# A change to a kernel

A Trainium2 kernel in raw Bass. Each change is traced through the code before it is run; then its result is given, and at the end why.

## The inputs

From the reference program:

~~~python
D_MODEL = 1024
BATCH = 1
SEQ = 512
DEPTH = 1
HEAD_DIM = 64
N_HEADS = D_MODEL // HEAD_DIM
N_HEADS_A = N_HEADS // 2
N_HEADS_B = N_HEADS - N_HEADS_A
DILATED_CONFIGS = ((128, 1), (512, 4), (2048, 16))
BLOCK = 128
KV_RANK = D_MODEL // 8
IDX_HEADS = 8
IDX_DIM = 64
IDX_SCALE = (IDX_HEADS * IDX_DIM) ** -0.5
TOPK_MAX = 256
D_FF = -(-8 * D_MODEL // (3 * 256)) * 256
EPS = 1e-6
SPLITS = (N_HEADS_A * HEAD_DIM, N_HEADS_A * HEAD_DIM, N_HEADS_A * HEAD_DIM,
          N_HEADS_B * HEAD_DIM, KV_RANK,
          IDX_HEADS * IDX_DIM, IDX_DIM, IDX_HEADS)
D_IN = sum(SPLITS)
D_MIX = 2 * D_MODEL
D_CONV = D_MIX // 2
D_LRU = D_MIX - D_CONV
CONV_GROUPS = 8
LRU_HEADS = 8
LRU_HEAD_DIM = D_LRU // LRU_HEADS
CONV_KERNEL = 31
SHORT_CONV = 4
LRU_C = 8.0
D_IN_2 = 3 * D_CONV + 2 * D_LRU
_drawn_inputs = setup_inputs
def setup_inputs(seed=0):
    out = dict(first_inputs(seed))
    for name, value in second_inputs(seed + 1).items():
        if name != "x":
            out[name + "_2"] = value
    return out
def setup_inputs(seed=0):
    import zlib
    import numpy as np
    out = dict(_drawn_inputs(seed))
    spreads = {}
    factors = {'b_ada': 3.321,
     'g_attn': 3.475,
     'kv_norm_g': 8.0,
     'g_ffn': 8.0,
     'dw_b_2': 6.475,
     'cln_g_2': 3.789,
     'cln_b_2': 8.0,
     'pw2_b_2': 7.011,
     'br_2': 46.048,
     'bi_2': 8.0}
    for name, (base, spread) in spreads.items():
        noise = np.random.default_rng([zlib.crc32(name.encode()), seed]).standard_normal(out[name].shape)
        drawn = base * np.exp(spread * noise) if base else spread * noise
        out[name] = __import__('jax').numpy.asarray(drawn.astype(out[name].dtype))
    for name, factor in factors.items():
        out[name] = (out[name] * factor).astype(out[name].dtype)
    return out
~~~

## The kernel

This version passes the check below. Parts that the changes do not touch are left out, as marked.

~~~python
from contextlib import ExitStack
import concourse.bass as bass
from concourse import mybir
F32 = mybir.dt.float32
F32R = mybir.dt.float32r
ALU = mybir.AluOpType
ACT = mybir.ActivationFunctionType
P = 128
T = 512
TT = T // P
D = 1024
KD = D // P
D_FF = 2816
KF = D_FF // P
HD = 64
NH = 8
TOPK = 128
EPS = 1e-6
BIG = 1.0e30
NCOL = 256
CONV = 31
SHORT = 4
PADV, PADL = CONV - 1, SHORT - 1
QSCALE = -(HD ** -0.5)
IDX_SCALE = (8 * 64) ** -0.5
W_IN_COLS = [2304, 2048, 2560, 1536, 1792, 0, 256, 512, 768, 1024, 1280]
N_IN = len(W_IN_COLS)
C_OUT = N_IN
# ... lines 29 to 31 left out
C_LRU = C_IN2 + 20
# ... lines 33 to 36 left out
ADA_FIRST, ADA_ATT, ADA_OUT, ADA_LOOP, ADA_DOWN = 8, 16, 20, 24, 35
ADA_EARLY = 3
ADA_AFTER = {5: 1, 6: 2, 8: 1, 9: 1, 10: 1, 11: 1, 12: 1}
ADA_PAIRS = ((0, 4), (1, 5), (2, 6), (3, 7))
ADA_PE = [c for pair in ADA_PAIRS for c in pair]
ADA_BUF = [0, 2, 5, 7, 1, 4, 6, 8] + [n % 4 for n in range(ADA_ATT - ADA_FIRST)] + [0, 2, 3, 9]
ADA_LATE = [ADA_DOWN] + list(range(ADA_OUT, ADA_LOOP))
N_PAIRS = NH
# ... lines 45 to 52 stand in the diff
def through(v):
    return 2 * v + 2
def pair_at(tick, late):
    g, i = divmod(tick - late, TT)
    return [g] if i == TT - 1 and 0 <= g < N_PAIRS else []
PAIRS = [(i, g) for i in range(1, TT) for g in range(NH // 2)]
FIRST_LOGITS = 6
ADA_STEPS = 2
# ... lines 61 to 64 left out
ADA_ORD = {c: n for n, c in enumerate(list(range(ADA_FIRST, ADA_OUT)) + list(range(ADA_LOOP, ADA_DOWN)) + ADA_LATE)}
ADA_DVE = ADA_ORD[ADA_LOOP]
ADA_ACC = [o % 4 if o < ADA_ORD[ADA_ATT] else o % 2 for o in range(ADA_DVE)]
# ... lines 68 to 94 left out
def build(nc, a, out):
    with ExitStack() as ctx:
        offset = [nc.sbuf_base + (-nc.sbuf_base) % 64]
        def fixed(name, shape, dt=F32, at=None):
            n = 4
            for s in shape[1:]:
                n *= s
            if at is None:
                at = offset[0]
                offset[0] += (n + 63) // 64 * 64
                assert offset[0] <= nc.sbuf_usable_end, (name, offset[0])
            return nc.alloc_sbuf_tensor_at(name, shape, dt, offset=at), at
# ... lines 107 to 114 left out
        tmp = [fixed(f"tmp{b}", [P, T])[0] for b in range(4)]
# ... lines 116 to 118 left out
        vcol, _ = fixed("vcol", [P, 512])
        mod, _ = fixed("mod", [P, 72])
# ... lines 121 to 125 left out
        wi_sb, _ = fixed("wi_sb", [P, TT, 8])
        negmax, at_negmax = fixed("negmax", [P, 64])
        gains2, _ = fixed("shifted_gains", [P, 2, KD], at=at_negmax)
        cols, _ = fixed("norm_columns", [P, 8, TT], at=at_negmax)
        fourths, _ = fixed("fourths", [P, 1], at=at_negmax + 192)
        expsum, _ = fixed("expsum", [P, 64])
        expinv, at_expinv = fixed("expinv", [P, 64])
        nothing, _ = fixed("nothing", [P, 8], at=at_expinv)
# ... lines 134 to 137 left out
        causal, _ = fixed("causal_sb", [P, 2, P])
        ada_bufs = [fixed("ada_stage0", [P, KD, NCOL])[0]]
        ada1, at_stage1 = fixed("ada_stage1", [P, KD, NCOL])
        ada_bufs.append(ada1)
        ada_acc = [fixed(f"ada_acc{b}", [P, 2, NCOL])[0] for b in range(2)]
        qaT, at_qa = fixed("qaT", [P, 4, T])
        kaT, at_ka = fixed("kaT", [P, 4, T])
        va, at_va = fixed("va", [P, TT, T])
        qbT, at_qb = fixed("qbT", [P, 4, T])
        x_nat, _ = fixed("x_nat", [P, TT, D], at=at_qa)
        at_score = offset[0]
        score = [None] + [fixed(f"score{i}", [P, P * (i + 1)])[0] for i in range(1, TT)]
        work = [None] + [fixed(f"work{i}", [P, P * (i + 1)])[0] for i in range(1, TT)]
        probs = tmp[2:4] + [fixed(f"probs{b}", [P, T], at=at_score + 2048 * b)[0] for b in range(2)]
        top8 = [None] + [fixed(f"top8_{i}", [P, 8])[0] for i in range(1, TT)]
        qiT, at_qi = fixed("qiT", [P, 4, T])
        kbT, _ = fixed("kbT", [P, 4, T], at=at_hi + 4 * 4 * T)
        vb, _ = fixed("vb", [P, 4, TT, P], at=at_lo + 4 * 4 * T)
        spread_sums = rstd
        kiT, at_ki = fixed("kiT", [P, T])
        ckv, at_ckv = fixed("ckv", [P, TT, P])
        ckvT, _ = fixed("ckvT", [P, T])
# ... lines 160 to 166 stand in the diff
        table = [fixed(f"table{b}", [P, T])[0] for b in range(2)]
        table += [fixed(f"table{b + 2}", [P, T], at=at_stage1 + 4096 + 2048 * b)[0] for b in range(2)]
        kvg, _ = fixed("kvg", [P, P])
        for b, at in enumerate((at_va, at_ka, at_qb, at_qi, at_score, at_ki, at_pairT, at_qa), start=2):
            ada_bufs.append(fixed(f"ada_stage{b}", [P, KD, NCOL], at=at)[0])
        ada_stage = [ada_bufs[b] for b in ADA_BUF]
        x_sq, _ = fixed("x_squared", [P, TT, D], at=at_lo)
        ada_row = [ada_acc[o % 2][:, o // 2 % 2, :] for o in range(4)]
        wiT, _ = fixed("wiT", [P, T], at=at_comb[0])
        vrow, _ = fixed("vrow", [P, 4, P], at=at_wuv)
# ... lines 177 to 198 left out
        psum = ctx.enter_context(nc.psum_tensor("bank", [P, 8, 512], F32))
        bank = [psum[:, b, :] for b in range(8)]
# ... lines 201 to 216 left out
        s_wused = sem("w_used")
# ... lines 218 to 226 left out
        s_adamm = sem("ada_acc_used")
        s_mod = sem("mod_ready")
# ... lines 229 to 257 left out
        s_acc = sem("in_acc_ready")
        s_free = sem("in_acc_free")
# ... lines 260 to 263 left out
        s_ckvT = sem("ckvT_ready")
        s_wiT = sem("indexer_weights_turned")
        s_wi = sem("indexer_weights_ready")
        s_lg = sem("logits_ready")
        s_relu = sem("relu_ready")
        s_score = sem("score_added")
        s_top = sem("topk_step")
# ... lines 271 to 273 left out
        s_s = sem("scores_ready")
        s_min = sem("min_ready")
        s_exp = sem("exp_ready")
        s_inv = sem("expinv_ready")
        s_t = sem("probs_turned")
        s_pt = sem("probsT_ready")
        s_pv = sem("pv_done")
        s_kp = sem("head_keys_projected")
        s_kb = sem("head_keys_copied")
# ... lines 283 to 348 left out
        def _(sp):
# ... lines 350 to 358 left out
            def ada_dma(c):
                if ada_use(c) > 1:
                    last = max(o for o in range(c) if ADA_BUF[o] == ADA_BUF[c])
# ... lines 362 to 452 left out
            for s in range(2 * TT):
                half, t = divmod(s, TT)
                cols = slice(half * D // 2, (half + 1) * D // 2)
# ... lines 456 to 459 left out
        def _(pool):
            def lo(n, b):
# ... lines 462 to 493 left out
            for p in range(NH // 2):
# ... lines 495 to 497 left out
                for i in range(TT):
                    for m in range(2):
                        s, n = 2 * (TT * p + i) + m, P * (i + 1)
                        if s == 0:
                            pool.wait_ge(s_top, TOP_STEPS)
                        if s >= 4:
                            pool.wait_ge(s_min, 2 * N_A + s - 3)
                        t = table[(NH + 2 * p + m) % 4][:, T - n:T]
                        held = causal[:, 0, :] if i == 0 else work[i][:]
                        nc.gpsimd.tensor_tensor(comb[s % 4][:, 0:n], t, held, ALU.add).then_inc(s_comb, 1)
# ... lines 508 to 517 left out
            for p in range(KD // 2):
# ... lines 519 to 523 left out
                lo(n, n % 2)
# ... lines 525 to 528 left out
                if p < KD // 2 - 1:
                    lo(n + 1, (n + 1) % 2)
            lo_loop(first_y + KD - 1, C_END)
        @block.tensor
        def _(pe):
            def chunk_ready(n):
# ... lines 535 to 546 stand in the diff
                    mm = pe.matmul(dst, wl, rhs_hi(k), start=False, stop=(last and k == n_k - 1))
                return mm
            def abreast(tiles, j, ks=range(KD)):
                for k in ks:
                    normed_parts(j, k)
                    for dst, b, cols, ready in tiles:
                        wh, wl = w_hi[b][:, k, cols], w_lo[b][:, k, cols]
                        pe.matmul(dst, wh, act_hi[:, k, :], start=(k == 0), stop=False)
                        pe.matmul(dst, wh, act_lo[:, k, :], start=False, stop=False)
                        mm = pe.matmul(dst, wl, act_hi[:, k, :], start=False, stop=(k == KD - 1))
                        if k == KD - 1:
                            mm.then_inc(ready, 1)
            def tile_tokens(dst, b, cols, t, wait=None):
                ts = slice(t * P, (t + 1) * P)
                for k in range(KD):
                    if wait:
                        wait(k)
# ... lines 564 to 676 left out
            hi = lambda k: act_hi[:, k, :]
            lo = lambda k: act_lo[:, k, :]
            t_acc = [0]
            def acc_bank():
                t = t_acc[0]
                if t in (6, 7):
                    pe.wait_ge(s_free, t - 5)
                elif t >= 8:
# ... lines 685 to 690 stand in the diff
                    return
                p, (i, g) = pairs.pop(0)
                if p == 0:
                    pe.wait_ge(s_free, 7)
                elif p == 1:
                    pe.wait_ge(s_ckvn, 1)
                    pe.wait_ge(s_wi, 1)
                else:
                    pe.wait_ge(s_score, 2 * (p - 1))
                n = P * (i + 1)
                for m in range(2):
                    half = slice(HD * m, HD * m + HD)
                    mm = pe.matmul(bank[logit_banks(p)[m]][:, 0:n], qiT[half, g, i * P:(i + 1) * P], kiT[half, 0:n],
                                   start=True, stop=True)
                mm.then_inc(s_lg, 1)
# ... lines 706 to 710 left out
            for n in range(N_IN):
# ... lines 712 to 716 left out
                if n == 0:
                    chunk_ready(1)
                    dst = [acc_bank()[:] for _ in range(4)]
                    for j in range(len(ADA_PAIRS)):
                        if j + 1 < len(ADA_PAIRS):
                            ada_pair(j + 1)
                        first = [(dst[0], 0, slice(0, P), s_acc), (dst[1], 0, slice(P, 2 * P), s_wused)]
                        second = [(dst[2], 1, slice(P, 2 * P), s_acc), (dst[3], 1, slice(0, P), s_wused)]
                        for tiles in ((first + second,) if j + 1 < len(ADA_PAIRS) else (first, second)):
                            abreast(tiles, 0, (2 * j, 2 * j + 1))
                elif n == 1:
                    pass
# ... lines 729 to 734 stand in the diff
                else:
# ... lines 736 to 756 stand in the diff
                            pe.wait_ge(s_score, 2 * len(PAIRS) - 2)
                            for t in range(TT):
# ... lines 759 to 770 stand in the diff
                if kb >= 2:
                    pe.wait_ge(s_vb, kb - 1)
                else:
# ... lines 774 to 796 stand in the diff
                        mm = pe.transpose(bank[TURN_BANK[m]][:, kb * P:(kb + 1) * P], probs[s % 4][:, kb * P:(kb + 1) * P], ident[:])
                    mm.then_inc(s_t, 1)
            def spread_inverse(g):
                pe.wait_ge(s_inv, g + 1)
                if g >= 1:
                    pe.wait_ge(s_mlo, g)
                else:
                    pe.wait_ge(s_vb, TT)
                for i in range(TT):
                    for m in range(2):
                        c = 2 * (TT * g + i) + m
                        mm = pe.matmul(bank[PAIR_BANK[(g + 1) % 2]][HD * m:HD * m + HD, i * P:(i + 1) * P],
                                       expinv[:, c:c + 1].to_broadcast([P, HD]), ident[:], start=True, stop=True)
                mm.then_inc(s_rsum, 1)
            def weigh(v):
                g, i = UNITS[v]
                qs = slice(i * P, (i + 1) * P)
                pe.wait_ge(s_pt, through(v))
                if v == 0:
                    pe.wait_ge(s_vb, TT - 1)
                elif i == 0:
                    pe.wait_ge(s_rcopy, g)
                o = bank[PAIR_BANK[g % 2]]
                for kb in range(i + 1):
# ... lines 821 to 831 stand in the diff
                pe.matmul(dst, w_hi[b][:, k, cols], act_hi[:, k, :], start=(k == 0), stop=False)
                pe.matmul(dst, w_hi[b][:, k, cols], act_lo[:, k, :], start=False, stop=False)
                mm = pe.matmul(dst, w_lo[b][:, k, cols], act_hi[:, k, :], start=False, stop=(k == KD - 1))
                if k == KD - 1:
                    mm.then_inc((s_racc, s_wused)[t], 1)
            first_steps = {N_U - 1: [(0, 0), (1, 0)], N_U: [(2, 0), (3, 0)], N_U + 1: [(4, 0), (5, 0), (0, 1), (1, 1)],
# ... lines 838 to 861 stand in the diff
                if t % 2 == 0:
                    pe.wait_ge(s_lo, n + 1)
                if t >= 4:
                    pe.wait_ge(s_res, t - 3)
                tile(bank[OUT_BANK[t % 4]][:], n % 2, slice((t % 2) * P, (t % 2 + 1) * P), KD, hi, lo).then_inc((s_racc, s_wused)[t % 2], 1)
                while ada_at[0] < ADA_OUT and ADA_ITEMS * (ada_at[0] - ADA_ATT + 1) <= ADA_TILE * t:
# ... lines 868 to 871 left out
            def gu_modulations(j):
# ... lines 873 to 876 left out
                mm.then_inc(s_adamm, 1)
# ... lines 878 to 886 left out
            tile(bank[3][:], b1, high, KD, hi, lo).then_inc(s_wused, 1)
            gu_modulations(0)
            with pe.Fori(1, KF // 2) as j:
                for q in range(2):
                    b = (C_GU + q) % 2
                    pe.wait_ge(s_lo, j * 2 + (C_GU + q + 1))
                    for m in range(2):
                        pe.wait_ge((s_silu, s_up)[q], j * 2 + (1 + m))
                        tile(bank[2 * q + m][:], b, slice(m * P, (m + 1) * P), KD, hi, lo).then_inc((s_guacc, s_wused)[m], 1)
                gu_modulations(j)
            for m2 in range(KD // 2):
                for g, (k0, kn) in enumerate(((0, 8), (8, 8), (16, 6))):
                    n = C_DOWN + 3 * m2 + g
                    pe.wait_ge(s_lo, n + 1)
                    for m in range(2):
# ... lines 902 to 908 left out
                        mm = tile(bank[t % 4][:], n % 2, slice(m * P, (m + 1) * P), kn,
                                  lambda k, k0=k0: ff_hi[:, k0 + k, :], lambda k, k0=k0: ff_lo[:, k0 + k, :],
                                  first=(g == 0), last=(g == 2))
# ... lines 912 to 957 left out
            def residual_tile(n0, t, rhs_hi, rhs_lo, free, ready):
# ... lines 959 to 962 left out
                tile(bank[t % 4][:], n % 2, slice((t % 2) * P, (t % 2 + 1) * P), KD, rhs_hi, rhs_lo,
                     wait=ready if t == 0 else None).then_inc((s_racc, s_wused)[t % 2], 1)
            lru_done = [0]
            def lru_steps(count):
                for _ in range(count):
                    t, k = divmod(lru_done[0], KD)
                    n, cols = C_LRU + t // 2, slice((t % 2) * P, (t % 2 + 1) * P)
# ... lines 970 to 998 left out
            with pe.Fori(0, 2) as j:
                for q in range(2):
                    b = (C_PW2 + q) % 2
                    pe.wait_ge(s_lo, j * 2 + (C_PW2 + q + 1))
                    for m in range(2):
                        pe.wait_ge(s_res, 3 * KD - 3 + 2 * q + m)
                        pe.wait_ge(s_yc, j * 4 + (2 * q + m + 1))
                        tile(bank[2 * q + m][:], b, slice(m * P, (m + 1) * P), KD,
                             lambda k: ln_hi[:, k, :], lambda k: ln_lo[:, k, :],
                             wait=(lambda k: pe.wait_ge(s_lnlo, k + 1)) if (q, m) == (0, 0) else None).then_inc((s_pacc, s_wused)[m], 1)
# ... lines 1009 to 1033 left out
        def _(act):
            def hi_part(n, b, half):
                act.wait_ge(s_stage[b], half * 16 + 16)
                if not isinstance(n, int) or n >= 2:
                    act.wait_ge(s_wused, n - 1)
                nc.scalar.activation(w_hi[b][:], w_stage[b][:], ACT.Copy).then_inc(s_hi, 1)
# ... lines 1040 to 1057 left out
            def squares(ready, src=None, gains=False, between=None, behind=None):
# ... lines 1059 to 1061 left out
                for k in range(KD):
                    ready(k)
                    if gains:
                        if 2 <= k < KD - 1:
                            act.wait_ge(s_gsqused, k - 1)
                        dst = tmp[2] if k == 0 else tmp[3] if k == KD - 1 else bank[6]
# ... lines 1068 to 1070 left out
                    dst = rstd if k == 0 else tmp[1] if k == KD - 1 else bank[square_bank(k)]
# ... lines 1072 to 1074 left out
                if gains:
                    act.wait_ge(s_gcol, 1)
                    nc.scalar.activation(cols[:, 6, :], bank[7][:, 0:TT], ACT.Sqrt, bias=eps[:, 1:2], scale=1.0 / D).then_inc(s_sdg, 1)
# ... lines 1078 to 1080 left out
                nc.scalar.activation(cols[:, 4, :], bank[0 if gains else 6][:, 0:TT], ACT.Sqrt, bias=eps[:, 0:1], scale=1.0 / D).then_inc(s_sd, 1)
            splits = [0]
            def act_hi_parts(shift, banks):
                j = splits[0]
                splits[0] += 1
                for k in range(KD):
                    act.wait_ge(s_u, KD * j + k + 1)
                    nc.scalar.activation(act_hi[:, k, :], bank[banks[k % 2]][:], ACT.Identity, bias=modc(shift + k)).then_inc(s_ahi, 1)
# ... lines 1089 to 1091 left out
            for j in range(len(ADA_PAIRS)):
                for o in (2 * j, 2 * j + 1):
# ... lines 1094 to 1096 left out
                    nc.scalar.activation(ada_row[o % 4], bank[5 + o % 2][:, 0:NCOL], ACT.Copy).then_inc(s_rowsb, 1)
                act.wait_ge(s_mod1, 2 * j + 2)
                for k in (2 * j, 2 * j + 1):
                    act.wait_ge(s_u, k + 1)
                    nc.scalar.activation(act_hi[:, k, :], tmp[k % 2][:], ACT.Identity, bias=modc(SH1 + k)).then_inc(s_ahi, 1)
            tiles = [0]
            firsts = [0]
            def arrived(n, last):
                if last:
                    act.wait_ge(s_wused, n + 1)
                else:
                    firsts[0] += 1
                    act.wait_ge(s_acc, firsts[0])
            def take(n, last, dst, src, scale=1.0):
                t = tiles[0]
                arrived(n, last)
# ... lines 1113 to 1118 stand in the diff
                if not pairs:
                    return
                p, (i, g) = pairs.pop(0)
                b, n = logit_banks(p)[0], P * (i + 1)
                act.wait_ge(s_lg, p + 1)
                nc.scalar.activation(psum[:, b:b + 2, 0:n], psum[:, b:b + 2, 0:n], ACT.Relu).then_inc(s_relu, 1)
            for n in range(N_IN):
                if n == 0:
                    act.wait_ge(s_stage[0], 32)
                    act.wait_ge(s_wused, 1)
                    nc.scalar.activation(w_hi[0][:, :, 0:P], w_stage[0][:, :, 0:P], ACT.Copy).then_inc(s_halfhi, 1)
                    nc.scalar.activation(w_hi[0][:, :, P:NCOL], w_stage[0][:, :, P:NCOL], ACT.Copy).then_inc(s_hi, 1)
                    take(n, False, qiT[:, 1, :], whole).then_inc(s_free, 1)
                    take(n, True, qiT[:, 2, :], whole).then_inc(s_free, 1)
                elif n == 1:
                    take(n, False, qiT[:, 0, :], whole).then_inc(s_free, 1)
                    take(n, True, ckvT[:], whole).then_inc(s_free, 1)
                elif n == 2:
                    take(n, False, qiT[:, 3, :], whole).then_inc(s_free, 1)
                    act.wait_ge(s_ckvt, 1)
                    nc.scalar.activation(ckv[:].rearrange("p t r -> p (t r)"), bank[2][:], ACT.Copy).then_inc(s_ckvn, 1)
                    t = tiles[0]
                    arrived(n, True)
                    nc.scalar.activation(kiT[0:HD, :], bank[in_bank(t)][0:HD, :], ACT.Copy)
# ... lines 1143 to 1167 stand in the diff
                if n == 4:
                    act.wait_ge(s_ckv, TT)
                    nc.scalar.activation(ckv_ss[:, 1, :], ckv_ss[:, 0, :], ACT.Sqrt, bias=eps[:, 0:1], scale=1.0 / P).then_inc(s_ckvsd, 1)
                if n == 6:
# ... lines 1172 to 1203 stand in the diff
                if n + 2 < C_END:
                    hi_part(n + 2, n % 2, (n + 2) // 2)
            def out_tile(k):
                if k % 2 and k < KD - 1:
                    after(C_OUT + k // 2)
                act.wait_ge(s_res, k + 1)
            squares(out_tile)
            after(C_OUT + 3)
            act.wait_ge(s_mod, 3)
# ... lines 1213 to 1215 left out
            with act.Fori(0, KF // 2) as j:
                for q in range(2):
                    for m in range(2):
                        if q == 0:
                            act.wait_ge((s_guacc, s_wused)[m], j * 2 + (1, C_GU + 1)[m])
                            act.wait_ge(s_up, j * 2 + (1 + m))
                            nc.scalar.activation(tmp[m][:], bank[m][:], ACT.Silu).then_inc(s_silu, 1)
# ... lines 1223 to 1226 left out
            nc.scalar.activation(lam_t[:, 1, :], lam_t[:, 0, :], ACT.Exp, scale=-1.0).then_inc(s_lama, 1)
# ... lines 1228 to 1236 left out
            nc.scalar.activation(gains2[:, 1, :], gains2[:, 0, :], ACT.Sqrt, bias=eps[:, 0:1]).then_inc(s_gains, 1)
# ... lines 1238 to 1281 left out
            for slot in range(KD, C_LRU - C_IN2):
                n = C_IN2 + slot
                dst, func, lead = ((l_pad, ACT.Copy, PADL), (lgate, ACT.Silu, 0), (cgate, ACT.Silu, 0))[(slot - KD) // 4]
# ... lines 1285 to 1331 left out
            for half in range(2):
                for t in range(1, TT, 2):
                    act.wait_ge(s_ot, TT * half + t + 1)
                    nc.scalar.activation(o_nat[:, t, half * 512:(half + 1) * 512], bank[TAIL_BANK[half][t]][:], ACT.Copy,
                                         scale=cols[:, 5, t:t + 1]).then_inc(s_on, 1)
        @block.vector
        def _(dve):
# ... lines 1339 to 1356 left out
            def ada_step(c, t):
# ... lines 1358 to 1368 left out
                if t == KD - 2 and late is None:
                    last = [q for q in range(o) if ADA_ACC[q] == ADA_ACC[o]]
# ... lines 1371 to 1442 left out
            for j in range(len(ADA_PAIRS)):
# ... lines 1444 to 1455 left out
                for k in (2 * j, 2 * j + 1):
                    dve.wait_ge(s_ahi, k + 1)
                    V.scalar_tensor_tensor(act_lo[:, k, :], tmp[k % 2][:], modc(SH1 + k),
                                           act_hi[:, k, :].bitcast(F32), ALU.add, ALU.subtract).then_inc(s_alo, 1)
# ... lines 1460 to 1465 left out
            V.memset(nothing[:, 5:6], 0.0).then_inc(s_mod, 2)
            ada_done = [0]
            def ada_more(count, chunks):
                for _ in range(count):
                    c, t = divmod(ada_done[0], ADA_ITEMS)
                    if c < len(chunks):
                        ada_step(chunks[c], t)
                        ada_done[0] += 1
            def score_sum(p, m):
                i, g = PAIRS[p]
                h, n, s = 2 * g + m, P * (i + 1), 2 * p + m
                src, w = bank[logit_banks(p)[m]][:, 0:n], wi_sb[:, i, h:h + 1]
                dve.wait_ge(s_relu, p + 1)
                if h == 0:
                    V.tensor_scalar(score[i][:], src, w, None, ALU.mult).then_inc(s_score, 1)
                else:
                    dve.wait_ge(s_score, s)
                    V.scalar_tensor_tensor(score[i][:], src, w, score[i][:], ALU.mult, ALU.add).then_inc(s_score, 1)
            window = list(range(ADA_FIRST, ADA_ATT))
            ada_more(ADA_EARLY * ADA_ITEMS, window)
            dve.wait_ge(s_ckvn, 1)
            for t in range(TT):
                V.tensor_tensor_reduce(tmp[2][:, t * P:(t + 1) * P], ckv[:, t, :], ckv[:, t, :], 1.0, 0.0,
                                       ALU.mult, ALU.add, ckv_ss[:, 0, t:t + 1]).then_inc(s_ckv, 1)
            dve.wait_ge(s_wi, 1)
# ... lines 1491 to 1497 stand in the diff
                    dve.wait_ge(s_ckv, TT + 1)
                    dve.wait_ge(s_const, 16 * NCONST)
                    for t in range(TT):
# ... lines 1501 to 1532 stand in the diff
                    dve.wait_ge(s_exp, s - 1)
                V.tensor_tensor_reduce(tmp[s % 2][:, 0:n], bank[SCORE_BANK[s // 2 % 2][s % 2]][:, 0:n], t, 1.0, 3.0e38,
                                       ALU.add, ALU.min, negmax[:, s:s + 1]).then_inc(s_min, 1)
            def least_of(v):
                g, i = UNITS[v]
                n = P * (i + 1)
                for m in range(2):
                    s, h = 2 * v + m, 2 * g + m
                    if v < N_A:
                        dve.wait_ge(s_tab, h + 1)
                        least(s, n, table[h % 4][:, T - n:T])
# ... lines 1544 to 1549 stand in the diff
            def invert_sums(g):
# ... lines 1551 to 1559 stand in the diff
                V.tensor_tensor(o[:], o[:], spread_sums[:], ALU.mult).then_inc(s_tok, 1)
# ... lines 1561 to 1577 stand in the diff
            def residual(n0, gain, groups=1, gained=False, banks=range(4), between=0, chunks=()):
                r0 = added[0]
                added[0] += KD
                for k in range(KD + 1):
                    ada_more(between, chunks)
                    if k >= 1:
                        add_squares(k - 1, gained)
                    if k < KD:
                        dve.wait_ge(*((s_wused, n0 + groups * (k // 2 + 1)) if k % 2 else (s_racc, (r0 + k) // 2 + 1)))
                        V.scalar_tensor_tensor(xT[:, k, :], bank[banks[k % 4]][:], gain(k), xT[:, k, :], ALU.mult, ALU.add).then_inc(s_res, 1)
            def residual_2(n0, r0, t):
                dve.wait_ge(*((s_wused, n0 + t // 2 + 1) if t % 2 else (s_racc, (r0 + t) // 2 + 1)))
                V.scalar_tensor_tensor(xT[:, t, :], bank[t % 4][:], scale1[:, 3, t:t + 1], xT[:, t, :],
                                       ALU.mult, ALU.add).then_inc(s_res, 1)
            ada_done[0] = 0
            residual(C_OUT, lambda k: modc(GA1 + k), banks=OUT_BANK, between=ADA_TILE, chunks=list(range(ADA_ATT, ADA_OUT)))
            dve.wait_ge(s_adamm, ADA_DVE)
            ms = slice(2 * ADA_ATT, 2 * ADA_OUT)
            V.tensor_tensor(mod[:, ms], bank[7][:, ms], vcol[:, ms], ALU.add).then_inc(s_mod, 1)
            dve.wait_ge(s_mod, 4)
# ... lines 1598 to 1600 left out
            dve.wait_ge(s_mod, 5)
# ... lines 1602 to 1606 left out
            with dve.Fori(0, KF // 2) as j:
                dve.wait_ge(s_adaloop, j * 16 + 16)
                dve.wait_ge(s_adamm, j + ADA_DVE)
# ... lines 1610 to 1806 left out
TOP_STEPS = 3 + (TOPK // 8) * 6 + 6
LAM_STEPS = 12
N_IN_TILES = 22
# ... lines 1810 to 1834 left out
        elif name not in ("c", "c_2", "kv_norm_g"):
# ... lines 1836 to 1852 left out
~~~

## The check

Each version is built for the chip and then run in the instruction-level simulator with its race detector on. The run must end, and the outputs must be finite and agree with the reference within bounds. A version can fail by a data race, a semaphore race, a deadlock, NaN or inf, wrong values, a read of memory that it has not written, or a refusal by the build. The simulator fills memory that was never written with NaN and refuses most reads of bytes that still belong to an earlier tile. The race detector takes semaphore waits and drains, with what follows from them, as order. Queue order serves between TensorE's matmuls and transposes, except in the row-tile case below; on another engine it does not order a compute instruction's write after an earlier compute instruction's read, whatever the distance. It also counts as data races, when nothing orders them, two engines on one PSUM bank and 32-partition quadrant, reads included; two matmuls from different row tiles of one tiling mode into one bank and quadrant; and two Pool instructions in which different Q7 cores both read or both write the same 16 partitions, the cores being counted from each operand's start partition. A wait on an engine's compute instruction covers its earlier compute instructions. Most reads of SBUF or PSUM bytes last written under another tensor's name are refused, padding included.

## Change 1, to the kernel above

~~~diff
--- before.py
+++ after.py
@@ -45,8 +45,8 @@
 UNITS = [(g, i) for g in range(N_PAIRS) for i in range(TT)]
 N_A = NH // 2 * TT
 N_U = len(UNITS)
-TURN_LAG, WEIGH_LAG = 1, 2
-SCORE_BANK = ((0, 3), (4, 5))
+TURN_LAG, WEIGH_LAG = 1, 3
+SCORE_BANK = ((4, 5), (0, 3))
 TURN_BANK = (6, 7)
 PAIR_BANK = (2, 1)
 OUT_BANK = (0, 3, 2, 1)
@@ -160,7 +160,8 @@
         wuk, _ = fixed("wuk", [P, 4, P])
         wuv, at_wuv = fixed("wuv", [P, NH, HD])
         pairT0, at_pairT = fixed("pairT0", [P, 2, TT, P])
-        pairT = [pairT0, fixed("pairT1", [P, 2, TT, P], at=at_stage1)[0]]
+        pairT = [pairT0, fixed("pairT1", [P, 2, TT, P], at=at_stage1)[0],
+                 fixed("pairT2", [P, 2, TT, P], at=at_ckv)[0]]
         ada_acc += [fixed(f"ada_acc{b + 2}", [P, 2, NCOL], at=at_pairT + 2048 * b)[0] for b in range(2)]
         comb, at_comb = map(list, zip(*[fixed(f"comb{b}", [P, T]) for b in range(2)]))
         comb += [fixed(f"comb{b + 2}", [P, T], at=at_qi + 2048 * b)[0] for b in range(2)]
@@ -535,12 +536,10 @@
                 pe.wait_ge(s_lo, n + 1)
             def normed_parts(j, k):
                 pe.wait_ge(s_alo, KD * j + k + 1)
-            def tile(dst, b, cols, n_k, rhs_hi, rhs_lo, first=True, last=True, wait=None, halfway=None):
+            def tile(dst, b, cols, n_k, rhs_hi, rhs_lo, first=True, last=True, wait=None):
                 for k in range(n_k):
                     if wait:
                         wait(k)
-                    if halfway and k == n_k // 2:
-                        halfway()
                     wh, wl = w_hi[b][:, k, cols], w_lo[b][:, k, cols]
                     pe.matmul(dst, wh, rhs_hi(k), start=(first and k == 0), stop=False)
                     pe.matmul(dst, wh, rhs_lo(k), start=False, stop=False)
@@ -685,6 +684,20 @@
                     pe.wait_ge(s_free, t - 1 + (t - 2 >= 5))
                 t_acc[0] += 1
                 return bank[in_bank(t)]
+            def scores(v):
+                g, i = UNITS[v]
+                n = P * (i + 1)
+                qs = slice(i * P, (i + 1) * P)
+                q, k, p = (qaT, kaT, g) if v < N_A else (qbT, kbT, g - NH // 2)
+                if v >= 2:
+                    pe.wait_ge(s_min, through(v - 2))
+                if v == 1:
+                    pe.wait_ge(s_free, N_IN_TILES)
+                if v == N_A:
+                    pe.wait_ge(s_kb, NH // 2)
+                for m in range(2):
+                    half = slice(HD * m, HD * m + HD)
+                    pe.matmul(bank[SCORE_BANK[v % 2][m]][:, 0:n], q[half, p, qs], k[half, p, 0:n], start=True, stop=True).then_inc(s_s, 1)
             pairs = list(enumerate(PAIRS))
             def logits():
                 if not pairs:
@@ -729,6 +742,11 @@
                 elif n >= 9:
                     for tp in range(2):
                         dst = acc_bank()
+                        if (n, tp) == (N_IN - 1, 1):
+                            pe.wait_ge(s_free, N_IN_TILES - 3)
+                            pe.wait_ge(s_score, 2 * len(PAIRS))
+                            pe.wait_ge(s_ckvT, 1)
+                            scores(0)
                         for t in (2 * tp, 2 * tp + 1):
                             mm = tile_tokens(dst[:, (t % 2) * NCOL:(t % 2 + 1) * NCOL], b, slice(0, NCOL), t)
                         mm.then_inc((s_acc, s_wused)[tp], 1)
@@ -736,21 +754,21 @@
                     for m in range(2):
                         if (n, m) == (2, 1):
                             chunk_ready(n)
-                        tile(acc_bank()[:], b, slice(m * P, (m + 1) * P), KD, hi, lo,
-                             halfway=logits if n >= 3 else None).then_inc((s_acc, s_wused)[m], 1)
+                        tile(acc_bank()[:], b, slice(m * P, (m + 1) * P), KD, hi, lo).then_inc((s_acc, s_wused)[m], 1)
                         ada_next(ADA_AFTER.get(t_acc[0] - 1, 0))
                         if (n, m) == (2, 0):
                             pe.wait_ge(s_free, 4)
                             for t in range(TT):
                                 mm = pe.transpose(bank[2][:, t * P:(t + 1) * P], ckvT[:, t * P:(t + 1) * P], ident[:])
                             mm.then_inc(s_ckvt, 1)
-                        if (n, m) == (2, 1):
+                        if (n, m) == (3, 0):
                             pe.wait_ge(s_free, 7)
                             for t in range(TT):
                                 mm = pe.transpose(bank[3][:, t * 8:(t + 1) * 8], wiT[HD:HD + 8, t * P:(t + 1) * P],
                                                   ident[HD:HD + 8, HD:HD + 8])
                             mm.then_inc(s_wiT, 1)
                         if n >= 3:
+                            logits()
                             logits()
                         if (n, m) == (6, 1):
                             pe.wait_ge(s_ckv, CKV_STEPS)
@@ -759,12 +777,11 @@
                                 mm = pe.transpose(bank[4][:, t * P:(t + 1) * P], ckv[:, t, :], ident[:])
                             mm.then_inc(s_ckvt, 1)
             assert not pairs and t_acc[0] == N_IN_TILES
-            pe.wait_ge(s_free, N_IN_TILES + 1)
-            pe.wait_ge(s_score, 2 * len(PAIRS))
-            pe.wait_ge(s_ckvT, 1)
             pe.wait_ge(s_late, 32)
             def head_keys(p):
-                if p >= 2:
+                if p == 1:
+                    pe.wait_ge(s_free, N_IN_TILES + 1)
+                elif p >= 2:
                     pe.wait_ge(s_kb, p - 1)
                 pe.matmul(bank[PAIR_BANK[p % 2]][:], wuk[:, p, :], ckvT[:], start=True, stop=True).then_inc(s_kp, 1)
             def head_values(kb):
@@ -774,23 +791,13 @@
                     pe.wait_ge(s_kb, 3 + kb)
                 pe.matmul(bank[PAIR_BANK[kb % 2]][:], ckvT[:, kb * P:(kb + 1) * P], wuv[:].rearrange("r h d -> r (h d)"),
                           start=True, stop=True).then_inc(s_vp, 1)
-            def scores(v):
-                g, i = UNITS[v]
-                n = P * (i + 1)
-                qs = slice(i * P, (i + 1) * P)
-                q, k, p = (qaT, kaT, g) if v < N_A else (qbT, kbT, g - NH // 2)
-                if v >= 2:
-                    pe.wait_ge(s_min, through(v - 2))
-                if v == N_A:
-                    pe.wait_ge(s_kb, NH // 2)
-                for m in range(2):
-                    half = slice(HD * m, HD * m + HD)
-                    pe.matmul(bank[SCORE_BANK[v % 2][m]][:, 0:n], q[half, p, qs], k[half, p, 0:n], start=True, stop=True).then_inc(s_s, 1)
             def turn(v):
                 g, i = UNITS[v]
                 pe.wait_ge(s_exp, through(v))
                 if v >= 1:
                     pe.wait_ge(s_pt, through(v - 1))
+                else:
+                    pe.wait_ge(s_mod, 3)
                 for m in range(2):
                     s = 2 * v + m
                     for kb in range(i + 1):
@@ -821,11 +828,11 @@
                     for m in range(2):
                         h = 2 * g + m
                         vals = va[:, kb, h * HD:(h + 1) * HD] if v < N_A else vb[:, g - NH // 2, kb, m * HD:(m + 1) * HD]
-                        mm = pe.matmul(o[HD * m:HD * m + HD, qs], vals, pairT[v % 2][:, m, kb, :], start=(kb == 0), stop=(kb == i))
+                        mm = pe.matmul(o[HD * m:HD * m + HD, qs], vals, pairT[v % 3][:, m, kb, :], start=(kb == 0), stop=(kb == i))
                 mm.then_inc(s_pv, 2)
             def first_out(k, t):
                 if k == 0 and t == 0:
-                    pe.wait_ge(s_min, through(N_U - 2))
+                    pe.wait_ge(s_min, through(N_U - 1))
                     pe.wait_ge(s_lo, C_OUT + 1)
                 b, cols, dst = C_OUT % 2, slice(t * P, (t + 1) * P), bank[OUT_BANK[t]][:]
                 pe.wait_ge(s_mlo, k + 1)
@@ -838,24 +845,39 @@
                            N_U + 2: [(2, 1), (3, 1), (4, 1), (5, 1), (6, 0), (6, 1), (7, 0), (7, 1)]}
             assert ada_at[0] == ADA_ATT
             head_keys(0)
+            scores(1)
+            turn(0)
             head_keys(1)
-            scores(0)
             head_keys(2)
+            scores(2)
             head_keys(3)
             head_values(0)
-            head_values(1)
-            for tick in range(N_U + 3):
+            turn(1)
+            scores(3)
+            for kb in range(1, TT):
+                head_values(kb)
+            for tick in range(WEIGH_LAG, N_U, 2):
+                weigh(tick - WEIGH_LAG)
+                for g in pair_at(tick, 2):
+                    spread_inverse(g)
+                turn(tick - TURN_LAG)
                 if tick + 1 < N_U:
                     scores(tick + 1)
-                if TURN_LAG <= tick < N_U + TURN_LAG:
-                    turn(tick - TURN_LAG)
-                if tick < 2:
-                    head_values(2 + tick)
-                for g in pair_at(tick, 2):
-                    spread_inverse(g)
-                if WEIGH_LAG <= tick < N_U + WEIGH_LAG:
-                    weigh(tick - WEIGH_LAG)
-                for k, t in first_steps.get(tick, ()):
+                if tick + 2 < N_U:
+                    scores(tick + 2)
+                if tick + 1 == N_U:
+                    weigh(tick + 1 - WEIGH_LAG)
+                    for k, t in first_steps[tick]:
+                        first_out(k, t)
+                turn(tick + 1 - TURN_LAG)
+                if tick + 1 < N_U:
+                    weigh(tick + 1 - WEIGH_LAG)
+            for tick in range(N_U, N_U + 3):
+                if tick in (N_U, N_U + 1):
+                    if tick == N_U + 1:
+                        spread_inverse(N_PAIRS - 1)
+                    weigh(tick - 2)
+                for k, t in first_steps[tick]:
                     first_out(k, t)
             for t in range(2, KD):
                 n = C_OUT + t // 2
@@ -1113,6 +1135,12 @@
                 i = nc.scalar.activation(dst, src(bank[in_bank(t)]), ACT.Copy, scale=scale)
                 tiles[0] += 1
                 return i
+            def exponentials(s, n):
+                act.wait_ge(s_min, s + 1)
+                if s >= 4:
+                    act.wait_ge(s_t, s - 3)
+                nc.scalar.activation(probs[s % 4][:, 0:n], tmp[s % 2][:, 0:n], ACT.Exp, bias=negmax[:, s:s + 1],
+                                     scale=-1.0, accum_out=expsum[:, s:s + 1]).then_inc(s_exp, 1)
             whole = lambda b: b[:]
             pairs = list(enumerate(PAIRS))
             def relus():
@@ -1143,25 +1171,29 @@
                     nc.scalar.activation(kiT[HD:P, :], bank[in_bank(t)][0:HD, :], ACT.Copy).then_inc(s_free, 1)
                     nc.scalar.activation(wiT[HD:HD + 8, :], bank[in_bank(t)][HD:HD + 8, :], ACT.Copy, scale=IDX_SCALE).then_inc(s_free, 1)
                     tiles[0] += 1
-                    act.wait_ge(s_wiT, 1)
-                    nc.scalar.activation(wi_sb[:].rearrange("p t h -> p (t h)"), bank[3][:, 0:TT * 8], ACT.Copy).then_inc(s_wi, 1)
                 elif n >= 9:
                     if n == 9:
                         act.wait_ge(s_adaacc, ADA_ORD[ADA_ATT - 1] + 1)
                     for tp in range(2):
                         vs = slice((n - 9) * NCOL, (n - 8) * NCOL)
+                        if (n, tp) == (N_IN - 1, 1):
+                            for m in range(2):
+                                exponentials(m, P)
                         take(n, tp == 1, va[:, 2 * tp:2 * tp + 2, vs], lambda b: b[:].rearrange("p (t c) -> p t c", t=2)).then_inc(s_free, 1)
                 else:
                     if n == 7:
                         act.wait_ge(s_adaacc, ADA_ORD[ADA_ATT - 1] + 1)
                     for m in range(2):
-                        relus()
                         if n <= 4:
                             take(n, m == 1, qbT[:, 2 * (n - 3) + m, :], whole).then_inc(s_free, 1)
                         elif n <= 6:
                             take(n, m == 1, qaT[:, 2 * (n - 5) + m, :], whole, QSCALE).then_inc(s_free, 1)
                         else:
                             take(n, m == 1, kaT[:, 2 * (n - 7) + m, :], whole).then_inc(s_free, 1)
+                        if (n, m) == (3, 0):
+                            act.wait_ge(s_wiT, 1)
+                            nc.scalar.activation(wi_sb[:].rearrange("p t h -> p (t h)"), bank[3][:, 0:TT * 8], ACT.Copy).then_inc(s_wi, 1)
+                        relus()
                         relus()
                 if 0 < n < N_IN - 1:
                     hi_part(n + 2, n % 2, (n + 2) // 2)
@@ -1172,32 +1204,31 @@
                     act.wait_ge(s_ckvt, 2)
                     nc.scalar.activation(ckvT[:], bank[4][:], ACT.Copy).then_inc(s_ckvT, 1)
             assert tiles[0] == N_IN_TILES
-            for p in range(NH // 2):
+            def copy_keys(p):
                 act.wait_ge(s_kp, p + 1)
                 nc.scalar.activation(kbT[:, p, :], bank[PAIR_BANK[p % 2]][:], ACT.Copy, scale=QSCALE).then_inc(s_kb, 1)
-            def exponentials(s, n):
-                act.wait_ge(s_min, s + 1)
-                if s >= 4:
-                    act.wait_ge(s_t, s - 3)
-                nc.scalar.activation(probs[s % 4][:, 0:n], tmp[s % 2][:, 0:n], ACT.Exp, bias=negmax[:, s:s + 1],
-                                     scale=-1.0, accum_out=expsum[:, s:s + 1]).then_inc(s_exp, 1)
             def turned(v):
                 g, i = UNITS[v]
                 n = P * (i + 1)
                 act.wait_ge(s_t, through(v))
-                if v >= 2:
-                    act.wait_ge(s_pv, through(v - 2))
-                nc.scalar.activation(pairT[v % 2][:, :, 0:i + 1, :].rearrange("p m k q -> p m (k q)"),
+                if v >= 3:
+                    act.wait_ge(s_pv, through(v - 3))
+                nc.scalar.activation(pairT[v % 3][:, :, 0:i + 1, :].rearrange("p m k q -> p m (k q)"),
                                      psum[:, TURN_BANK[0]:TURN_BANK[1] + 1, 0:n], ACT.Copy).then_inc(s_pt, 2)
-            for tick in range(N_U + 3):
+            hi_part(C_OUT + 1, (C_OUT + 1) % 2, (C_OUT + 1) // 2)
+            copy_keys(0)
+            for tick in range(1, N_U + 4):
                 if tick < N_U:
                     for m in range(2):
                         exponentials(2 * tick + m, P * (UNITS[tick][1] + 1))
+                if tick == 2:
+                    copy_keys(3)
                 if TURN_LAG <= tick < N_U + TURN_LAG:
                     turned(tick - TURN_LAG)
                 if tick == 1:
-                    hi_part(C_OUT + 1, (C_OUT + 1) % 2, (C_OUT + 1) // 2)
-                for g in pair_at(tick, 3):
+                    copy_keys(1)
+                    copy_keys(2)
+                for g in pair_at(tick, 4):
                     act.wait_ge(s_tok, g + 1)
                     nc.scalar.activation(act_hi[:, g, :], bank[PAIR_BANK[g % 2]][:], ACT.Copy).then_inc(s_mhi, 1)
             def after(n):
@@ -1491,7 +1522,8 @@
             for p in range(len(PAIRS)):
                 for m in range(2):
                     score_sum(p, m)
-                    ada_more(ADA_STEPS, window)
+                if p % 2:
+                    ada_more(4 * ADA_STEPS, window)
                 if p == 8:
                     dve.wait_ge(s_ckvsd, 1)
                     V.reciprocal(ckv_ss[:, 2, :], ckv_ss[:, 1, :]).then_inc(s_ckv, 1)
@@ -1501,32 +1533,6 @@
                         V.scalar_tensor_tensor(ckv[:, t, :], ckv[:, t, :], ckv_ss[:, 2, t:t + 1], kvg[:],
                                                ALU.mult, ALU.mult).then_inc(s_ckv, 1)
             ada_more(ADA_ITEMS * len(window), window)
-            dve.wait_ge(s_score, 2 * len(PAIRS))
-            top = 0
-            for i in range(1, TT):
-                d = score[i][:, i * P:(i + 1) * P]
-                V.tensor_tensor(d, d, causal[:, 1, :], ALU.min).then_inc(s_top, 1)
-                top += 1
-            for r in range(TOPK // 8):
-                for i in range(1, TT):
-                    dve.wait_ge(s_top, top - 2)
-                    V.max(top8[i][:], (score if r == 0 else work)[i][:]).then_inc(s_top, 1)
-                    top += 1
-                for i in range(1, TT):
-                    dve.wait_ge(s_top, top - 2)
-                    V.match_replace(work[i][:], top8[i][:], (score if r == 0 else work)[i][:], -3.0e38).then_inc(s_top, 1)
-                    top += 1
-            for i in range(1, TT):
-                dve.wait_ge(s_top, top - 2)
-                V.tensor_tensor(work[i][:], work[i][:], score[i][:], ALU.is_equal).then_inc(s_top, 1)
-                top += 1
-            for i in range(1, TT):
-                dve.wait_ge(s_top, top - 2)
-                V.tensor_scalar(work[i][:], work[i][:], BIG, None, ALU.mult).then_inc(s_top, 1)
-                top += 1
-            assert top == TOP_STEPS
-            dve.wait_ge(s_adamm, ADA_ORD[ADA_ATT])
-            V.tensor_tensor(mod[:, 16:2 * ADA_ATT], bank[7][:, 16:2 * ADA_ATT], vcol[:, 16:2 * ADA_ATT], ALU.add).then_inc(s_mod, 1)
             def least(s, n, t):
                 dve.wait_ge(s_s, s + 1)
                 if s >= 2:
@@ -1544,6 +1550,33 @@
                     else:
                         dve.wait_ge(s_comb, s - 2 * N_A + 1)
                         least(s, n, comb[s % 4][:, 0:n])
+            dve.wait_ge(s_score, 2 * len(PAIRS))
+            top = 0
+            for i in range(1, TT):
+                d = score[i][:, i * P:(i + 1) * P]
+                V.tensor_tensor(d, d, causal[:, 1, :], ALU.min).then_inc(s_top, 1)
+                top += 1
+            for r in range(TOPK // 8):
+                for i in range(1, TT):
+                    dve.wait_ge(s_top, top - 2)
+                    V.max(top8[i][:], (score if r == 0 else work)[i][:]).then_inc(s_top, 1)
+                    top += 1
+                for i in range(1, TT):
+                    dve.wait_ge(s_top, top - 2)
+                    V.match_replace(work[i][:], top8[i][:], (score if r == 0 else work)[i][:], -3.0e38).then_inc(s_top, 1)
+                    top += 1
+            dve.wait_ge(s_adamm, ADA_ORD[ADA_ATT])
+            V.tensor_tensor(mod[:, 16:2 * ADA_ATT], bank[7][:, 16:2 * ADA_ATT], vcol[:, 16:2 * ADA_ATT], ALU.add).then_inc(s_mod, 1)
+            least_of(0)
+            for i in range(1, TT):
+                dve.wait_ge(s_top, top - 2)
+                V.tensor_tensor(work[i][:], work[i][:], score[i][:], ALU.is_equal).then_inc(s_top, 1)
+                top += 1
+            for i in range(1, TT):
+                dve.wait_ge(s_top, top - 2)
+                V.tensor_scalar(work[i][:], work[i][:], BIG, None, ALU.mult).then_inc(s_top, 1)
+                top += 1
+            assert top == TOP_STEPS
             def copy_values(kb):
                 dve.wait_ge(s_vp, kb + 1)
                 V.tensor_copy(vb[:, :, kb, :], bank[PAIR_BANK[kb % 2]][:].rearrange("p (g c) -> p g c", g=NH // 2)).then_inc(s_vb, 1)
@@ -1551,9 +1584,10 @@
                 sums = slice(2 * TT * g, 2 * TT * (g + 1))
                 dve.wait_ge(s_exp, 2 * TT * (g + 1))
                 V.reciprocal(expinv[:, sums], expsum[:, sums]).then_inc(s_inv, 1)
-            def scale_pair(g):
+            def copy_spread(g):
                 dve.wait_ge(s_rsum, g + 1)
                 V.tensor_copy(spread_sums[:], bank[PAIR_BANK[(g + 1) % 2]][:]).then_inc(s_rcopy, 1)
+            def scale_pair(g):
                 dve.wait_ge(s_pv, 2 * TT * (g + 1))
                 dve.wait_ge(s_rcopy, g + 1)
                 o = bank[PAIR_BANK[g % 2]]
@@ -1561,17 +1595,19 @@
             def low_pair(g):
                 dve.wait_ge(s_mhi, g + 1)
                 V.tensor_tensor(act_lo[:, g, :], bank[PAIR_BANK[g % 2]][:], act_hi[:, g, :].bitcast(F32), ALU.subtract).then_inc(s_mlo, 1)
-            for tick in range(N_U + 4):
+            for tick in range(1, N_U + 5):
                 if tick < N_U:
                     least_of(tick)
-                if tick < 3:
-                    for kb in ((0, 1), (2,), (3,))[tick]:
+                if tick in (2, 3):
+                    for kb in ((0,), (1, 2, 3))[tick - 2]:
                         copy_values(kb)
                 for g in pair_at(tick, 1):
                     invert_sums(g)
                 for g in pair_at(tick, 3):
+                    copy_spread(g)
+                for g in pair_at(tick, 4):
                     scale_pair(g)
-                for g in pair_at(tick, 4):
+                for g in pair_at(tick, 5):
                     low_pair(g)
             dve.wait_ge(s_mod, 3)
             added = [0]
~~~

### Trace

1. Hunks in order.
 - Constants: WEIGH_LAG becomes 3 and SCORE_BANK becomes ((4,5),(0,3)).
 - SBUF: a third pairT sits at `at_ckv`.
 - `tile` loses `halfway`. `scores` moves up and gains a wait on s_free for v == 1.
 - PE input loop: `scores(0)` goes before tile 21, the wiT transpose moves to (3,0), and both `logits()` follow each tile.
 - PE head_keys/turn: a moved s_free wait and a new s_mod wait. `weigh` indexes pairT by v % 3. `first_out` waits on `through(N_U - 1)`. The tick schedule is rewritten in steps of two.
 - ACT: early exponentials, the wi copy after tile 6, interleaved `copy_keys`, and `turned` modulo 3.
 - DVE: ada steps in groups of 8, `least_of(0)` inside top-k, `copy_spread` split off, and later scale/low ticks.

2. Input banks. From tile 8 on, tile t waits on `s_free >= t - 1 + 1 = t`. Tile 5 posts two increments, so the count after tile t >= 5 is t + 2, and each wait means that tile t-2 was copied. Two banks therefore alternate. The logit waits give banks (4,5) to even p (s_free 7) and (2,3) to odd p (s_ckvn and s_wi). `in_bank` itself is left out; tile 20 in bank 0 and tile 21 in bank 1 fits all the waits.

3. Does `scores(0)` overwrite live banks 4,5? It waits for s_score 24, so all 12 pairs are summed, and for s_ckvT 1, so bank 4 has been copied by ACT. kaT comes from tiles 14 to 17, and `s_free >= 19` means tile 17 is done. The two row halves go to different banks. Those three waits close it.

4. `scores(1)` writes banks 0 and 3. s_free 22 means tile 20 is copied, and bank 3 was freed by s_score 24. `head_keys(0)` writes bank 2, also free. `head_keys(1)` writes bank 1 after s_free 23, which is tile 21. `turn(0)` writes banks 6 and 7, while DVE reads bank 7 for `mod[:, 16:2 * ADA_ATT]`. The memset gives s_mod 2 and that add gives 3, so `pe.wait_ge(s_mod, 3)` orders the pair. The Trainium skill warns that reads on one bank and quadrant collide too; none stays open here.

5. Does moving wiT starve anything? At (3,0) PE issues tile 6, ada_next(2), waits s_free 7, transposes to bank 3, then p0, then p1 on s_wi. ACT takes tile 6, waits s_wiT, posts s_wi, then runs relus 0 and 1. The two ada chunks rest on DVE's three early chunks, which precede its s_wi wait. Later, after tile 8, chunk 11 needs DVE's items after p1; pairs 0 to 3 were issued by tile 7. With 8 items a chunk (ADA_ITEMS is left out), tile 12 needs five chunks, 40 items, against 48 available. No cycle.

6. Early `exponentials(0..1)` come before ACT's take of tile 21. They need s_min 2, from `least_of(0)`, which needs s_s 2 and the nearly finished top-k; none of that needs tile 21's copy. probs[0..1] are tmp[2:4], so score is untouched. probs[2..3] lie over score, and exps 2 and 3 follow `least_of(1)`, queued behind the last top-k step; a wait on it covers the `is_equal` reads. top counting is unchanged by the insertion.

7. pairT2 bytes: 2*4*128*4 = 4096, covering ckv (2048) and ckvT (2048), and ending where wuk begins. First writer: `turned(2)`, after s_t 6. `turn(2)` is queued in iteration tick=3, behind `head_values(3)`, the last ckvT reader, so s_t 6 covers it. ada_stage7 at at_ki overlaps, but ADA_BUF uses 7 only for chunk 3. Reads take kb <= i, just as written. Reuse: `turned(v)` waits s_pv through(v-3), which is 2 for v=3 and matches `weigh(0)`. Other possible users of at_ckv are in left-out lines.

8. First trips. ACT: hi_part(12) (s_wused 11, posted by tile 21), copy_keys(0), exps 2,3, turned(0), copy_keys(1), copy_keys(2), exps 4,5, copy_keys(3), turned(1). PE: head_keys(2) waits s_kb 1, scores(2) s_min 2, head_keys(3) s_kb 2, head_values(0) s_kb 3, turn(1) s_exp 4 and s_pt 2, scores(3) s_min 4, head_values(1) s_kb 4, head_values(2) s_vb 1, head_values(3) s_vb 2. DVE: tick 2 copies value 0, and tick 3 copies 1 to 3 after least_of(3), which needs scores(3), already issued. Every demand precedes in its queue. hi_part(12)'s staging load is left out on the SP side.

9. Middle, tick 9: weigh(6) needs s_pt 14; spread_inverse(1) into bank 2 needs s_inv 2 (DVE tick 8) and s_mlo 1. low_pair(0) is at DVE tick 8, fed by mhi at ACT tick 7 and scale_pair(0) at DVE tick 7. scale_pair(0) needs s_pv 8, from weigh(3) in iteration 5. weigh(4) in iteration 7 uses bank 1 after s_rcopy 1 (DVE tick 6). Does copy_spread(1) overwrite spread_sums while scale_pair(0) still reads it on the same engine? DVE queue order does not serve, but low_pair(0) waited on s_mhi 1, posted after ACT saw s_tok 1. That chain closes the hazard.

10. Last trips. Iteration 31 runs weigh(28), turn(30), weigh(29), first_out(0,0), first_out(1,0), turn(31). Output banks 0 and 3 were last used by scores(31), and `through(31)` = 64 covers least_of(31). That one needs s_exp 62 at most, which exps 60,61 supply after turn(28). Ticks 32 and 33 run weigh(30), spread_inverse(7), weigh(31). s_mlo 7 comes at DVE tick 32. copy_spread(7), scale and low fall at 34, 35 and 36, inside `range(1, N_U + 5)`; mhi at 35 is inside `range(1, N_U + 4)`. Output banks 2 and 1 follow s_mlo 8. weigh covers units 0 to 31 once each.

11. kbT and vb lie over the upper halves of act_hi and act_lo. copy_keys(0) follows s_kp 1, behind every input matmul. mhi for g=4 overwrites kbT[:,0] only after s_tok 5, which follows all of unit group 4's scores and weighs. The alias closes on those counts.

12. Weighing: no printed line leaves an unordered access, an unmet wait or a changed value. The riskiest new access is pairT2 over ckvT, closed by `act.wait_ge(s_t, through(v))` with turn(2) behind head_values(3). The residual risk is in the left-out placements and SP waits. The forecast is a pass.

Verdict before the run: it passes the check (chance of passing: 80 in 100).

### Result

The version passed the check. It also gave the right result on a Trainium2 chip.

## Why change 1 passed

A near version failed with a data race:

~~~text
PsumBankConflict: PSUM bank conflict (core 0): PE WRITE(bank) and the earlier DVE READ(bank) both use PSUM bank 7, partitions 0-31, and nothing orders them: the earlier instruction is DVE instruction #262 and engine PE is only synchronized with DVE instructions through #255.
Prior Instruction I-6519 : DVE TensorTensor wait:S[ada_acc_used]>=8 out=[dt.float32@mod_66_set+16:[[72, 128], [1, 16]]] in=[dt.float32@bank_set+3600:[[4096, 128], [1, 16]], dt.float32@vcol_65_set+16:[[512, 128], [1, 16]]] op=AluOpType.add  update:S[mod_ready]++1
[cut]
~~~

From that version to this one:

~~~diff
--- before.py
+++ after.py
@@ -797,4 +797,6 @@
                 if v >= 1:
                     pe.wait_ge(s_pt, through(v - 1))
+                else:
+                    pe.wait_ge(s_mod, 3)
                 for m in range(2):
                     s = 2 * v + m
@@ -1564,4 +1566,6 @@
                     V.match_replace(work[i][:], top8[i][:], (score if r == 0 else work)[i][:], -3.0e38).then_inc(s_top, 1)
                     top += 1
+            dve.wait_ge(s_adamm, ADA_ORD[ADA_ATT])
+            V.tensor_tensor(mod[:, 16:2 * ADA_ATT], bank[7][:, 16:2 * ADA_ATT], vcol[:, 16:2 * ADA_ATT], ALU.add).then_inc(s_mod, 1)
             least_of(0)
             for i in range(1, TT):
@@ -1574,6 +1578,4 @@
                 top += 1
             assert top == TOP_STEPS
-            dve.wait_ge(s_adamm, ADA_ORD[ADA_ATT])
-            V.tensor_tensor(mod[:, 16:2 * ADA_ATT], bank[7][:, 16:2 * ADA_ATT], vcol[:, 16:2 * ADA_ATT], ALU.add).then_inc(s_mod, 1)
             def copy_values(kb):
                 dve.wait_ge(s_vp, kb + 1)
~~~

The likeliest place to break was PSUM bank 7. `TURN_BANK = (6, 7)`, so `turn(0)` writes it, and the change moves `turn(0)` ahead of most of the head projections. DVE still has to read `bank[7][:, 16:2 * ADA_ATT]` for the modulation add.

The near version left that add behind the last six ranking steps (three `is_equal`, three `mult`), after `least_of(0)`. Its only path to `turn(0)` ran through s_min, the exponentials and s_exp, and that path ends at `least_of(0)`. The message matches: PE knows DVE through #255, six steps follow, and the add is #262. Its wait `S[ada_acc_used]>=8` is `ADA_ORD[ADA_ATT]`, and offset 3600 is 7 * 512 + 16.

This version puts the add before `least_of(0)`, so s_exp now covers it. It also adds `pe.wait_ge(s_mod, 3)` for v == 0: the memset gives 2 and the add gives 3. By the code either one would order the pair; each alone is not run. In the kernel before the change, the add stood before every `least`, so the s_exp wait protected it.

The rule that two engines may not meet unordered in one bank and quadrant comes from the message and the Trainium skill's PSUM page.

The trace in hindsight. The forecast was right. Step 4 decided it: it named `turn(0)` against DVE's read of bank 7 and closed it with `pe.wait_ge(s_mod, 3)`, the pair in the near version's message. It left out the second protection, the add's new place before `least_of(0)`.

The recounts hold: 24 score increments, s_free 19 for tile 17, 4096 bytes of pairT2, and s_pv 8 for `scale_pair(0)`.

Step 2 inferred the bank map, because `in_bank` and `logit_banks` are left out. Step 5 assumed 8 items a chunk, and steps 7 and 8 left other users of `at_ckv` and the staging load open. The pass shows that none of these led to a failure here.

To carry over. When a PE write to a PSUM bank is moved earlier, find each other engine's last read or write of that bank and check that a wait of PE leads back, directly or through a chain of waits, to that access or to a later compute instruction or drain of its engine. A chain that ends at an earlier instruction of that engine does not cover the access.
